# A change to a kernel

A Trainium2 kernel in raw Bass. Each change is traced through the code before it is run; then its result is given, and at the end why.

## The inputs

From the reference program:

~~~python
D_MODEL = 1024
BATCH = 1
SEQ = 256
DEPTH = 2
DEC_BATCH = 8
DEC_SEQ = 4
PAST_LEN = 2048
PAGE_SIZE = 128
N_MIXERS = 2
N_MLSTM_LAYERS = (DEPTH + 1) // 2
N_CMLP_LAYERS = DEPTH // 2
MLSTM_PROJ = 2
MLSTM_INNER = MLSTM_PROJ * D_MODEL
MLSTM_HEADS = 4
MLSTM_HEAD_DIM = MLSTM_INNER // MLSTM_HEADS
QKV_BLOCK = 4
N_QKV_BLOCKS = MLSTM_INNER // QKV_BLOCK
CONV_WIDTH = 4
MLSTM_CHUNK = 64
STAB_INIT = -1e30
CMLP_CHUNK = 128
CMLP_HIDDEN = 4 * D_MODEL
CMLP_HALF = CMLP_HIDDEN // 2
CMLP_GROUPS = 8
CMLP_GROUP_DIM = CMLP_HALF // CMLP_GROUPS
MOE_GROUPS = 4
MOE_EXPERTS_PER_GROUP = 8
MOE_TOP_GROUPS = 1
MOE_TOP_K = 2
MOE_HIDDEN = 512
kernel_name = 'mlstm_gmlp_hier_moe_decoder_step'
~~~

The reference program's inputs, by name, type and shape:

~~~text
x_prompt: float32 [1, 256, 1024]
x_sample: float32 [8, 4, 1024]
state_mlstm_C: float32 [1, 8, 4, 512, 512]
state_mlstm_n: float32 [1, 8, 4, 512]
state_mlstm_m: float32 [1, 8, 4]
state_mlstm_conv: float32 [1, 8, 3, 2048]
norm_mix: float32 [2, 1024]
norm_ffn: float32 [2, 1024]
norm_final: float32 [1024]
mlstm_w_up: float32 [1, 1024, 4096]
mlstm_conv_w: float32 [1, 4, 2048]
mlstm_conv_b: float32 [1, 2048]
mlstm_w_q: float32 [1, 512, 4, 4]
mlstm_w_k: float32 [1, 512, 4, 4]
mlstm_w_v: float32 [1, 512, 4, 4]
mlstm_w_ig: float32 [1, 6144, 4]
mlstm_b_ig: float32 [1, 4]
mlstm_w_fg: float32 [1, 6144, 4]
mlstm_b_fg: float32 [1, 4]
mlstm_skip: float32 [1, 2048]
mlstm_hn_w: float32 [1, 4, 512]
mlstm_w_down: float32 [1, 2048, 1024]
cmlp_w_in: float32 [1, 1024, 4096]
cmlp_b_in: float32 [1, 4096]
cmlp_ln_w: float32 [1, 2048]
cmlp_ln_b: float32 [1, 2048]
cmlp_w_s: float32 [1, 8, 128, 128]
cmlp_b_s: float32 [1, 8, 128]
cmlp_w_out: float32 [1, 2048, 1024]
cmlp_b_out: float32 [1, 1024]
moe_w_rg: float32 [2, 1024, 4]
moe_b_rg: float32 [2, 4]
moe_w_re: float32 [2, 4, 1024, 8]
moe_b_re: float32 [2, 4, 8]
moe_w_gate: float32 [2, 4, 8, 1024, 512]
moe_w_up: float32 [2, 4, 8, 1024, 512]
moe_w_down: float32 [2, 4, 8, 512, 1024]
~~~

## The kernel

This version passes the check below. Parts that the changes do not touch are left out, as marked.

~~~python
from contextlib import ExitStack
import concourse.bass as bass
from concourse import mybir
F32 = mybir.dt.float32
BF16 = mybir.dt.bfloat16
I32 = mybir.dt.int32
ALU = mybir.AluOpType
ACT = mybir.ActivationFunctionType
AX = mybir.AxisListType
P = 128
D = 1024
KD = D // P
NPROMPT = 256
NB = 8
SB = 4
NS = NB * SB
NT = NPROMPT + NS
TOK = [(0, 128), (128, 128), (256, NS)]
INNER = 2048
KI = INNER // P
H = 4
DH = INNER // H
MH = DH // P
XE = 3 + NPROMPT + NB * 7
XS = 3 + NPROMPT
KSCALE = DH ** -0.5
G = 4
EPG = 8
NE = G * EPG
F = 512
MF = F // P
CAP = 64
ROUNDS = -(-NT // CAP)
NSLOT = 2 * NT
SLOTS = NSLOT + CAP
CG = 8
PAGE = 4096
RING = 6
NEG = -1.0e30
ZLAG = 9
UPD = [(5, 6, 1, 2)[n % 4] for n in range(28)] + [5, 6, 5, 6]
UPD_BEFORE = [max([m for m in range(n) if UPD[m] == UPD[n]], default=None) for n in range(32)]
SPREAD = (1, 2, 3, 0)
EARLIER = 1024.0
def build(nc, A, O):
    with ExitStack() as ctx:
        def sb(name, shape, dt=F32):
            return ctx.enter_context(nc.sbuf_tensor(name, shape, dt))
        sems = {}
        def s(name):
            if name not in sems:
                sems[name] = ctx.enter_context(nc.semaphore("s_" + name))
            return sems[name]
        def at(t, off, *dims):
            n = 1
            for d in dims:
                n *= d
            v = t[:, off:off + n]
            if len(dims) == 1:
                return v
            if len(dims) == 2:
                return v.rearrange("p (a b) -> p a b", b=dims[1])
            return v.rearrange("p (a b c) -> p a b c", b=dims[1], c=dims[2])
        B = [ctx.enter_context(nc.psum_tensor(f"bank{i}", [P, 512], F32)) for i in range(8)]
# ... lines 65 to 68 left out
        before = sb("before", [P, P])
# ... lines 70 to 94 left out
        gfold = small[:, 50:58]
# ... lines 96 to 99 left out
        ring = sb("ring", [P, RING, PAGE])
# ... lines 101 to 107 left out
        xtok = at(arena, 9648, 3, D)
# ... lines 109 to 112 left out
        raw_vec = at(arena, 15792, 2, P)
# ... lines 114 to 116 left out
        z1 = at(high, 0, 2, DH)
# ... lines 118 to 124 left out
        notp = at(high, 3880, 4)
# ... lines 126 to 133 left out
        qz = at(high, 10048, MH, NT)
# ... lines 135 to 158 left out
        wsT = at(arena, 15360, CG, P)
        bsb = at(arena, 16384, CG, P)
        wsS = at(arena, 17408, CG, NS)
        rep = at(arena, 17664, 32)
        mixt = at(arena, 17696, NT)
        bnst = at(arena, 17984, 3, 4 * 6)
        mvc = at(arena, 18056, 3, 2)
        ytok = at(arena, 0, 3, D)
        V = {}
        vec_rows = [("norm_mix", 16), ("norm_ffn", 16), ("norm_final", 8), ("mlstm_conv_w", 64), ("mlstm_conv_b", 16),
                    ("cmlp_b_out", 8), ("mlstm_skip", 16), ("mlstm_hn_w", 16), ("cmlp_b_in", 32)]
# ... lines 170 to 173 left out
        def vec(name, k):
            return vecs[:, V[name] + k:V[name] + k + 1]
        NORM = [V["norm_mix"], V["norm_ffn"], V["norm_mix"] + 8, V["norm_ffn"] + 8, V["norm_final"]]
        place = {}
        count = [0] * RING
        for key, slots in (("up", [0, 1, 2, 0]), ("C", [(4 + p) % 3 for p in range(16)]), ("z", [2, 0, 1, 3]),
                           ("down", [4, 5, 3, 4]), ("in", [0, 1, 2, 3, 4, 5, 0, 1]), ("out", [2, 3, 4, 5])):
            for j, slot in enumerate(slots):
                count[slot] += 2 if key == "C" else 1
                place[key, j] = (slot, 16 * count[slot])
        def page(key, j):
            return ring[:, place[key, j][0], :]
        def landed(eng, key, j):
            slot, n = place[key, j]
            eng.wait_ge(s(f"page_landed{slot}"), n)
        def expert_pages(j):
            return (ring[:, 2 * j, :].rearrange("p (k f) -> p k f", k=KD),
                    ring[:, 2 * j + 1, :].rearrange("p (k f) -> p k f", k=KD),
                    ring[:, 4 + j, :].rearrange("p (k f) -> p k f", k=MF))
        def state(t, p, n):
            h, b = p // 4, 2 * (p % 4) + n
            return t[0, b, h].rearrange("(i p) v -> p i v", p=P)
        def cview(p, n):
            return page("C", p)[:, 2048 * n:2048 * n + 2048].rearrange("p (i v) -> p i v", v=DH)
        def sample_view(t):
            return t[:, XS:XE].rearrange("p (b x) -> p b x", x=7)
        block = ctx.enter_context(nc.Block())
        @block.sync
        def _(sp):
            def load(key, j, src, dst=None):
                slot, _ = place[key, j]
                sp.dma_start(page(key, j) if dst is None else dst, src).then_inc(s(f"page_landed{slot}"), 16)
            w_up = A["mlstm_w_up"][0].rearrange("(k p) n -> p k n", p=P)
            w_dn = A["mlstm_w_down"][0].rearrange("(k p) n -> p k n", p=P)
            w_in = A["cmlp_w_in"][0].rearrange("(k p) n -> p k n", p=P)
            w_out = A["cmlp_w_out"][0].rearrange("(k p) n -> p k n", p=P)
            def k8(v):
                return v.rearrange("p (k n) -> p k n", k=KD)
            def k16(v):
                return v.rearrange("p (k n) -> p k n", k=KI)
            def load_state(p):
                for n in range(2):
                    load("C", p, state(A["state_mlstm_C"], p, n), cview(p, n))
            for j, (t0, n) in enumerate(TOK):
                src = A["x_prompt"][0, t0:t0 + n, :] if j < 2 else A["x_sample"].rearrange("b s n -> (b s) n")
                sp.dma_start(xtok[0:n, j, :], src).then_inc(s("x_landed"), 16)
            for name, n in vec_rows:
                c0 = V[name]
                half, r0 = (0, c0) if c0 < 128 else (1, c0 - 128)
                a = A[name]
                flat = a if len(a.shape) == 1 else a.rearrange({2: "a b -> (a b)", 3: "a b c -> (a b c)"}[len(a.shape)])
                sp.dma_start(raw_vec[r0:r0 + n, half, :], flat.rearrange("(r p) -> r p", p=P)) \
                    .then_inc(s("vec_landed"), 16)
            def load_z(j):
                load("z", j, w_up[:, :, 2048 + 512 * j:2560 + 512 * j], k8(page("z", j)))
            for j in range(3):
                load("up", j, w_up[:, :, 512 * j:512 * j + 512], k8(page("up", j)))
            sp.wait_ge(s("xm_mm"), 4)
            load("up", 3, w_up[:, :, 1536:2048], k8(page("up", 3)))
            for p in range(2):
                sp.wait_ge(s("xm_mm"), 4 * (p + 2))
                load_state(p)
            sp.wait_ge(s("xm_mm"), 16)
            load_state(2)
            for p in range(16):
                sp.wait_ge(s(f"c_stored{p % 3}"), 32 * (p // 3 + 1))
                if p + 3 < 16:
                    load_state(p + 3)
                else:
                    load_z(p - 13)
            sp.wait_ge(s("num_mm"), 2 * H)
            for i in range(2):
                sp.wait_ge(s(f"cp_stored{i}"), 16 * 8)
# ... lines 247 to 254 left out
            def experts(L, base):
# ... lines 256 to 262 left out
                def turn(it, pair):
                    (g0, u0, d0), (g1, u1, d1) = expert_pages(0), expert_pages(1)
                    for slot, (dst, src, used) in enumerate((
                            (g0, gate, "gu_mm0"), (u0, up, "gu_mm0"), (g1, gate, "gu_mm1"), (u1, up, "gu_mm1"),
                            (d0, down, "y_mm"), (d1, down, "y_mm"))):
                        j = slot // 2 if slot < 4 else slot - 4
                        if slot in before_loop:
                            sp.wait_ge(s(before_loop[slot][0]), before_loop[slot][1])
                        sp.wait_ge(s(used), it)
                        sp.dma_start(dst, src[bass.ds(L * NE + 2 * pair + j, 1)].rearrange("a p k f -> p (a k) f")) \
                            .then_inc(s(f"expert_landed{slot}"), 16)
                with sp.Fori(0, 15) as i:
                    turn(i + base, i)
# ... lines 276 to 310 left out
            def link(ins):
                chain[0] += 1
                ins.then_inc(s("pool_chain"), 1)
                pool.wait_ge(s("pool_chain"), chain[0])
            def keep(t, pattern, base, mult, fill=0.0, op=ALU.is_ge):
                return pool.affine_select(out=t, in_=t, compare_op=op, fill=fill, base=base,
                                          pattern=pattern, channel_multiplier=mult)
# ... lines 318 to 386 left out
        def _(act):
            ld = [0]
            def get(dst, src):
                act.dma_start(dst, src, allow_slow_non_contiguous=True).then_inc(s("raw_landed"), 16)
# ... lines 391 to 404 left out
            def square(k):
                act.activation(hT[:, k, :], xT[:, k, :], ACT.Square).then_inc(s("sq"), 1)
            def norm(n, x_sem=None, x_before=0):
                if x_sem:
                    for k in range(KD):
                        act.wait_ge(s(x_sem), x_before + k + 1)
                        square(k)
                act.wait_ge(s("ss"), n + 1)
                act.activation(stdv, B[7][:, 0:NT], ACT.Sqrt, bias=eps6, scale=1.0 / D).then_inc(s("std"), 1)
# ... lines 414 to 456 left out
            for j, (_, n) in enumerate(TOK):
# ... lines 458 to 460 left out
                act.activation(tm[0:n, j, 8:12], b[:, 96:100], ACT.Exp).then_inc(s("tm"), 1)
            act.activation(decn[:], B[3][0:NB, 0:H], ACT.Exp).then_inc(s("tm"), 1)
            act.wait_ge(s("tm"), 10)
            for h in range(H):
# ... lines 465 to 480 left out
                for n in range(4):
                    act.wait_ge(s("spread_mm"), 4 * h + n + 1)
                    if n < 2 and h > 0:
                        act.wait_ge(s("parts"), 4 * h)
                    elif n >= 2:
                        act.wait_ge(s("parts"), 4 * h + n - 1)
                    act.activation(y16[:, n % 2, :], B[SPREAD[n]][:, :], ACT.Copy).then_inc(s("y1"), 1)
                def prompt_state_out(i):
                    n = MH * h + i
                    act.wait_ge(s("cp_mm"), n + 1)
                    if n >= 2:
                        act.wait_ge(s(f"cp_stored{i % 2}"), 16 * (n // 2))
                    act.activation(cst[:, i % 2, :], B[(0, 7)[i % 2]][:, :], ACT.Copy).then_inc(s("cp_out"), 1)
                    act.wait_ge(s("cp_out"), n + 1)
                    act.dma_start(O["C_p"][0, 0, h, 128 * i:128 * i + 128, :], cst[:, i % 2, :]) \
                        .then_inc(s(f"cp_stored{i % 2}"), 16)
                def states_out(p):
                    act.wait_ge(s("c_new"), 8 * (p + 1))
                    for n in range(2):
                        act.dma_start(state(O["C_s"], p, n), cview(p, n)).then_inc(s(f"c_stored{p % 3}"), 16)
                prompt_state_out(0)
                states_out(4 * h)
                prompt_state_out(1)
                prompt_state_out(2)
                states_out(4 * h + 1)
                prompt_state_out(3)
                states_out(4 * h + 2)
                act.wait_ge(s("np_mm"), h + 1)
                if h > 0:
                    act.wait_ge(s("np_stored"), 16 * h)
                act.activation(nst[:], B[0][0:1, :], ACT.Copy).then_inc(s("np_out"), 1)
                act.wait_ge(s("c_mm"), 32 * (h + 1))
                act.activation(snum, B[4][:, :], ACT.Copy).then_inc(s("snum"), 1)
                act.wait_ge(s("np_out"), h + 1)
                act.dma_start(O["n_p"][0, :, h, :], nst[:]).then_inc(s("np_stored"), 16)
                states_out(4 * h + 3)
                act.wait_ge(s("rden"), 2 * h + 1)
                for j in range(2):
                    act.activation(hhp[h][:, j, :], B[1 + j][:, :], ACT.Copy, scale=rden[:, j:j + 1]) \
# ... lines 520 to 523 left out
            for m in range(KI):
                act.wait_ge(s("z_mm"), m + 1)
                act.activation(zs[:, m, :], B[m % 4][:, 0:NT], ACT.Silu).then_inc(s("zs"), 1)
                if m == 3:
                    act.wait_ge(s("mv"), 12)
                    act.activation(mvsd, mvsd, ACT.Sqrt, bias=eps5).then_inc(s("hsd"), 1)
            def moe(L, base):
                norm(1 + 2 * L, ("down_add", "out_add")[L])
                for n in range(6):
                    j, c = divmod(n, 2)
                    t = TOK[j][1]
                    act.wait_ge(s("htok_mm"), 6 * L + n + 1)
                    act.activation(htok[0:t, j, 512 * c:512 * c + 512], B[n][0:t, :], ACT.Copy) \
                        .then_inc(s("htok"), 1)
                act.wait_ge(s("router_dve"), 3 * L + 1)
                act.activation(rt[:, 320:332], rt[:, 300:312], ACT.Exp).then_inc(s("router_act"), 1)
                act.wait_ge(s("router_dve"), 3 * L + 2)
                act.activation(rt[:, 343:346], rt[:, 340:343], ACT.Exp).then_inc(s("router_act"), 1)
                for n in range(1, 16, 2):
                    c, m = divmod(n, 8)
                    act.wait_ge(s("gather_mm"), 16 * L + n + 1)
                    act.activation(xsT[:, m, NT * c:NT * c + NT], B[n % 6][:, 0:NT], ACT.Copy) \
                        .then_inc(s("xs_a"), 1)
                act.wait_ge(s("table"), L + 1)
                rounds = act.value_load(table[0:1, ROUNDS * NE + 1:ROUNDS * NE + 2], min_val=1, max_val=ROUNDS)
                with act.Fori(0, rounds * 16) as i:
                    it = i + base
                    for j in range(2):
                        act.wait_ge(s(f"gu_mm{j}"), it + 1)
                        act.activation(sg[CAP:P, j, :], B[j][0:CAP, :], ACT.Silu).then_inc(s(f"sg{j}"), 1)
                    act.wait_ge(s("y_mm"), it + 1)
                    act.wait_ge(s("scatter_mm"), it * KD)
                    for c in range(2):
                        act.activation(ysb[:, F * c:F * c + F], B[2 + c][:, :], ACT.Copy).then_inc(s("y_out"), 1)
                last = act.value_load(table[0:1, ROUNDS * NE + 2:ROUNDS * NE + 3], min_val=0, max_val=ROUNDS * 16)
                return base + rounds * 16, base + last
            turns, last = moe(0, 0)
            norm(2, "moe_add", last * KD)
            for m in range(2 * KI):
# ... lines 563 to 565 left out
                    .then_inc(s("gelu"), 1)
                if m == KI + 3:
                    for j, (_, n) in enumerate(TOK):
                        act.wait_ge(s("vstat"), j + 1)
                        act.activation(mvc[0:n, j, 1:2], mvc[0:n, j, 1:2], ACT.Sqrt, bias=eps5[0:n]) \
                            .then_inc(s("vsd"), 1)
            _, last = moe(1, turns)
            norm(4, "moe_add", last * KD)
            for n in range(6):
                j, c = divmod(n, 2)
                t = TOK[j][1]
                act.wait_ge(s("y_tr"), n + 1)
                act.activation(ytok[0:t, j, 512 * c:512 * c + 512], B[n][0:t, :], ACT.Copy).then_inc(s("y_ready"), 1)
        @block.tensor
        def _(pe):
            mm, tr = pe.matmul, pe.transpose
            def sum_squares(n, k):
                pe.wait_ge(s("sq"), KD * n + k + 1)
                ins = mm(B[7][:, 0:NT], ones[:], hT[:, k, :], start=(k == 0), stop=(k == KD - 1),
                         skip_group_check=True)
                if k == KD - 1:
                    ins.then_inc(s("ss"), 1)
            pe.wait_ge(s("consts"), 1)
            pe.wait_ge(s("x_landed"), 48)
            for k in range(KD):
                if k >= 2:
                    pe.wait_ge(s("xT"), k - 1)
                for j, (t0, n) in enumerate(TOK):
                    ins = tr(B[k % 2][:, t0:t0 + n], xtok[0:n, j, 128 * k:128 * k + 128], ident[0:n, 0:n])
                ins.then_inc(s("x_tr"), 1)
            pe.wait_ge(s("vec_landed"), 16 * len(vec_rows))
            tr(B[2][:, 0:128], raw_vec[:, 0, :], ident[:])
            tr(B[2][:, 128:192], raw_vec[0:64, 1, :], ident[0:64, 0:64]).then_inc(s("raw_tr"), 1)
            pe.wait_ge(s("consts"), 2)
            for k in range(KD):
# ... lines 601 to 639 left out
            def normed(n):
                return lambda k: pe.wait_ge(s("h_norm"), KD * n + k + 1)
            def squares_behind(n):
                def after(m):
                    if m > 0:
                        sum_squares(n, m - 1)
                    if m == KD - 1:
                        sum_squares(n, m)
                return after
            dense("up", 4, 4, 512, KD, lambda k: hT[:, k, :], "xm_mm", lambda m: pe.wait_ge(s("xm_out"), 3 * m + 3),
                  first=normed(0), after=lambda m: pe.wait_ge(s("raw_out"), 2) if m == 0 else None)
            pe.wait_ge(s("raw_out"), 5)
            def gate_part(m):
                pe.wait_ge(s("q_out"), m + 1)
                pe.wait_ge(s("k_out"), m + 1)
                pe.wait_ge(s("v_out"), m + 1)
                for n, src in enumerate((qT[:, m, :], kT[:, m, :], vtr[:, m % 2, :])):
                    ins = mm(B[6][32 * n:32 * n + 8, 0:NT], wif[:, 16 * n + m, :], src,
                             start=(m == 0), stop=(m == KI - 1), skip_group_check=True)
                ins.then_inc(s("gate_part"), 1)
# ... lines 660 to 673 left out
                    gate_part(m - 1)
            gate_part(KI - 1)
            pe.wait_ge(s("gates_act"), 1)
            pe.wait_ge(s("gfold"), 1)
            mm(B[0][0:4, 0:NT], gfold[0:96, 0:4], gt[0:96, 0, :], start=True, stop=True)
            mm(B[1][0:4, 0:NT], gfold[0:96, 4:8], gt[0:96, 0, :], start=True, stop=True).then_inc(s("gates_pe"), 1)
            pe.wait_ge(s("q_out"), KI)
            pe.wait_ge(s("k_out"), KI)
# ... lines 682 to 689 left out
            def values_by_token(h):
                for j, (t0, t) in enumerate(TOK):
                    for i in range(MH):
                        m = MH * h + i
                        lhs = xe[:, m, 3 + t0:3 + t0 + t] if j < 2 else xms[:, m, :]
                        ins = mm(B[4 + j][0:t, 128 * i:128 * i + 128], lhs, bd[:, 2, m, :], start=True, stop=True)
                ins.then_inc(s("v_mm"), 1)
            def scores(h):
                for i in range(MH):
                    mm(B[7][:, 0:256], kT[:, MH * h + i, 0:128], qT[:, MH * h + i, 0:256],
                       start=(i == 0), stop=(i == MH - 1))
                for i in range(MH):
                    mm(B[7][:, 256:384], kT[:, MH * h + i, 128:256], qT[:, MH * h + i, 128:256],
                       start=(i == 0), stop=(i == MH - 1))
                for i in range(MH):
                    ins = mm(B[7][0:NS, 384:416], kT[:, MH * h + i, 256:288], qT[:, MH * h + i, 256:288],
                             start=(i == 0), stop=(i == MH - 1))
                ins.then_inc(s("st_mm"), 1)
# ... lines 708 to 711 left out
            for j, (t0, n) in enumerate(TOK):
                tr(B[2][0:n, 128 * j:128 * j + 128], rows[:, t0:t0 + n], ident[:])
            tr(B[3][0:NB, 0:H], catA[0:4, NT:NT + 8], ident[0:4, 0:4]).then_inc(s("gates_pe"), 1)
            pe.wait_ge(s("tm"), 10)
            pe.wait_ge(s("part_masks"), 1)
            for h in range(H):
                if h > 0:
                    pe.wait_ge(s("np_out"), h)
# ... lines 720 to 728 left out
                if h > 0:
                    pe.wait_ge(s("c_new"), 32 * h)
                    pe.wait_ge(s("hh"), 3 * h)
                    values_by_token(h)
# ... lines 733 to 739 left out
                def prompt_state(i, bank):
                    for j in range(2):
                        ins = mm(B[bank][:, :], wk[:, j, 128 * i:128 * i + 128], vtok[:, j, :],
                                 start=(j == 0), stop=(j == 1))
                    ins.then_inc(s("cp_mm"), 1)
                def between(b):
                    if b == 0 and h > 0:
                        scores(h)
                    elif b == 1:
                        pe.wait_ge(s("z1"), 4 * (h + 1))
                        prompt_state(0, 0)
                    elif b == 2:
                        pe.wait_ge(s("stw"), 3 * h + 3)
# ... lines 753 to 765 left out
                    elif b == 7:
                        pe.wait_ge(s("c_new"), 32 * h + 28)
                        mm(B[1][:, :], stw[:, 0:128], vtok[:, 0, :], start=True, stop=True)
                        mm(B[2][:, :], stw[:, 128:256], vtok[:, 0, :], start=True, stop=False)
# ... lines 770 to 772 left out
                        mm(B[3][:, 1:2], stw[:, 256:384], ones[:, 0:1], start=False, stop=True) \
                            .then_inc(s("num_mm"), 1)
                pe.wait_ge(s("qz"), 2 * h + 1)
                for b in range(NB):
                    p = 4 * h + b // 2
                    if b % 2 == 0:
                        landed(pe, "C", p)
                    cpage = page("C", p).rearrange("p (c v) -> p c v", v=DH)
                    for i in range(MH):
                        mm(B[4][NS * i:NS * i + NS, :], qz[:, i, NS * b:NS * b + NS], cpage[:, MH * (b % 2) + i, :],
                           start=(b == 0), stop=(b == NB - 1), skip_group_check=True)
                    if b % 4 == 0:
                        pe.wait_ge(s("parts"), 4 * h + 2 + b // 2)
                    g = 32 * (b % 4)
                    for i in range(MH):
                        n = MH * b + i
                        if UPD_BEFORE[n] is not None:
                            pe.wait_ge(s("c_new"), 32 * h + UPD_BEFORE[n] + 1)
                        mm(B[UPD[n]][:, :], wk8[g:g + 32, b // 4, 128 * i:128 * i + 128], v8[g:g + 32, b // 4, :],
                           start=True, stop=True).then_inc(s("c_mm"), 1)
                    between(b)
                pe.wait_ge(s("rden"), 2 * h + 1)
                mm(B[3][0:NS, 2:3], stw[0:NS, 384:416], ones[0:NS, 0:1], start=True, stop=False)
                pe.wait_ge(s("qz"), 2 * h + 2)
                for i in range(MH):
                    mm(B[3][0:NS, 2:3], ew[:, 32 * i:32 * i + 32], ones[:, 0:1], start=False, stop=(i == MH - 1))
# ... lines 799 to 802 left out
            pe.wait_ge(s("hh"), 3 * H)
            pe.wait_ge(s("c_new"), 32 * H)
            pe.wait_ge(s("np_out"), H)
            pe.wait_ge(s("ns_out"), H)
            def hidden(m):
                h, i = divmod(m, MH)
                pe.wait_ge(s("hn"), 3 * h + 3)
                if m >= 2:
                    pe.wait_ge(s("y_in"), m - 1)
                for j, (t0, n) in enumerate(TOK):
                    src = hhp[h][:, j, 128 * i:128 * i + 128] if j < 2 else hhs[h][0:NS, 128 * i:128 * i + 128]
                    ins = tr(B[4 + m % 2][:, t0:t0 + n], src, ident[0:n, 0:n])
                ins.then_inc(s("hn_tr"), 1)
# ... lines 816 to 913 left out
            def v_by_token(m):
                c = (m - 5) // 4
                if m == 5:
                    pe.wait_ge(s("ws_landed"), 16)
                    for g in range(CG):
                        ins = tr(B[4 + g // 4][:, 128 * (g % 4):128 * (g % 4) + 128], raw_ws[:, g, :], ident[:])
                        if g % 4 == 3:
                            ins.then_inc(s("ws_tr"), 1)
                    pe.wait_ge(s("ws_out"), 2)
                if m in (5, 9, 13, 17):
# ... lines 924 to 932 left out
                  first=normed(2), after=v_by_token)
            pe.wait_ge(s("vtk"), 12)
            pe.wait_ge(s("ws_masked"), 1)
            pe.wait_ge(s("rep"), 1)
            mm(B[4][0:NS, 0:CG * SB], rep[0:4, :], wsT[0:4, :, 0:SB], start=True, stop=True).then_inc(s("wsS_mm"), 1)
            pe.wait_ge(s("wsS"), 1)
            pe.wait_ge(s("v_norm"), 3)
            for m in range(KI):
                if m >= 4:
# ... lines 942 to 951 left out
            for n in range(6):
# ... lines 953 to 955 left out
                    if j == 0:
                        normed(4)(4 * c + k)
                    ins = tr(B[n][0:t, 128 * k:128 * k + 128], hT[:, 4 * c + k, t0:t0 + t], ident[:])
                ins.then_inc(s("y_tr"), 1)
        @block.vector
        def _(dve):
            chain = [0]
            def link(ins):
                chain[0] += 1
                ins.then_inc(s("dve_chain"), 1)
                dve.wait_ge(s("dve_chain"), chain[0])
            tt, ts, stt, copy = dve.tensor_tensor, dve.tensor_scalar, dve.scalar_tensor_tensor, dve.tensor_copy
            def norm(n):
                dve.wait_ge(s("std"), n + 1)
                link(dve.reciprocal(rstd, stdv))
                for k in range(KD):
                    stt(hT[:, k, :], xT[:, k, :], vecs[:, NORM[n] + k:NORM[n] + k + 1], rstd, ALU.mult, ALU.mult) \
                        .then_inc(s("h_norm"), 1)
            def raw_copies(n, copies):
                dve.wait_ge(s("raw_tr"), n)
                for dst, src in copies:
                    ins = copy(dst, src)
                ins.then_inc(s("raw_out"), 1)
# ... lines 979 to 991 left out
            dve.wait_ge(s("raw_out"), 5)
            dve.wait_ge(s("consts"), 6)
            dve.tensor_reduce(gfold, ident[:, 0:96].rearrange("p (g c) -> p c g", g=3)[:, 0:8, :], AX.X, ALU.add) \
                .then_inc(s("gfold"), 1)
            W = XE - 3
            for m in range(KI):
                dve.wait_ge(s("xm_out"), 3 * m + 3)
# ... lines 999 to 1044 left out
            tt(rows[96:100, NPROMPT:NT].rearrange(bs, s=SB), gt[0:4, 7, NPROMPT:NT].rearrange(bs, s=SB),
               Alast.unsqueeze(2).to_broadcast([4, NB, SB]), ALU.subtract).then_inc(s("gates_dve"), 1)
            for half in range(2):
                copy(spread[0:NS, half, :].rearrange("p (b c s) -> p b c s", b=4, c=8),
# ... lines 1049 to 1054 left out
            link(dve.tensor_reduce(notp[:, 3:4], prod[:, 2:6:3], AX.X, ALU.add))
            link(dve.tensor_reduce(notp[:, 2:3], prod[:, 1:8:3], AX.X, ALU.add))
            link(tt(notp[:, 2:3], notp[:, 2:3], notp[:, 3:4], ALU.add))
            ts(notp, notp, -1.0, None, ALU.mult).then_inc(s("part_masks"), 1)
            dve.wait_ge(s("part_masks"), 1)
            dve.wait_ge(s("tm"), 10)
            for h in range(H):
                dve.wait_ge(s("k_mm"), h + 1)
# ... lines 1063 to 1072 left out
                for i in range(MH):
                    ins = tt(qi[:, i], q[:, i], ib, ALU.mult)
                ins.then_inc(s("qz"), 1)
                if h == 0:
                    dve.wait_ge(s("cv_stored"), 32)
                def parts(n):
                    dst = (wk8, v8)[n % 2]
                    f = notp[:, 2 * (n % 2):2 * (n % 2) + 2]
                    y, z = y16[:, n % 2, :], z1[:, n % 2, :]
                    dve.wait_ge(s("y1"), 4 * h + n + 1)
                    stt(z, y, f[:, 0:1], B[SPREAD[n]][:, :], ALU.mult, ALU.add).then_inc(s("z1"), 1)
                    dve.wait_ge(s("z1"), 4 * h + n + 1)
                    link(copy(y, z))
                    stt(dst[:, n // 2, :], y, f[:, 1:2], z, ALU.mult, ALU.add).then_inc(s("parts"), 1)
                    dve.wait_ge(s("parts"), 4 * h + n + 1)
                def scores_and_normaliser():
                    dve.wait_ge(s("st_mm"), h + 1)
                    dve.wait_ge(s("e_masked"), 3 * h + 3)
                    for p, c0, c1 in ((P, 0, 256), (P, 256, 384), (NS, 384, 416)):
                        stt(stw[0:p, c0:c1], B[7][0:p, c0:c1], KSCALE, ew[0:p, c0:c1], ALU.mult, ALU.mult) \
                            .then_inc(s("stw"), 1)
                    dve.wait_ge(s("stw"), 3 * h + 3)
                    dve.wait_ge(s("qz"), 2 * h + 1)
                    npr = ew[:, 0:128].rearrange("p (i b s) -> p i b s", i=MH, s=SB)
                    for i in range(MH):
                        ins = tt(npr[:, i], qi[:, i],
                                 nT[:, i, h:32:H].unsqueeze(2).to_broadcast([P, NB, SB]), ALU.mult)
                    ins.then_inc(s("qz"), 1)
                def prompt_denominators():
                    dve.wait_ge(s("num_mm"), 2 * h + 1)
                    for j in range(2):
                        link(ts(dden[:, j:j + 1], B[3][:, j:j + 1], -1.0, None, ALU.mult))
                        link(stt(dden[:, j:j + 1], dden[:, j:j + 1], tm[:, j, 4 + h:5 + h], B[3][:, j:j + 1],
                                 ALU.max, ALU.max))
                    dve.reciprocal(rden[:, 0:2], dden[:, 0:2]).then_inc(s("rden"), 1)
                parts(0)
                parts(1)
                for b in range(NB):
                    cpage = page("C", 4 * h + b // 2).rearrange("p (c v) -> p c v", v=DH)
                    for i in range(MH):
                        c = cpage[:, MH * (b % 2) + i, :]
                        n = (NB * h + b) * MH + i
                        dve.wait_ge(s("c_mm"), n + 1)
                        stt(c, c, decb[:, h, b:b + 1], B[UPD[MH * b + i]][:, :], ALU.mult, ALU.add).then_inc(s("c_new"), 1)
                    if b == 0:
                        parts(2)
# ... lines 1119 to 1130 left out
            def hh(h, j):
                return hhp[h][:, j, :] if j < 2 else hhs[h][0:NS]
            dve.wait_ge(s("hh"), 3 * H)
            mean = rstd[:, 0:12]
            for h in range(H):
                for j, (_, n) in enumerate(TOK):
                    c = 3 * h + j
                    link(dve.bn_stats(lnst[0:n], hh(h, j)))
                    link(dve.bn_aggr(stdv[0:n, 2 * c:2 * c + 2], lnst[0:n]))
                    copy(mvsd[0:n, c:c + 1], stdv[0:n, 2 * c + 1:2 * c + 2]).then_inc(s("mv"), 1)
            dve.wait_ge(s("hsd"), 1)
            link(dve.reciprocal(mean, mvsd))
            for h in range(H):
# ... lines 1144 to 1164 left out
                def v3(o, n):
                    return rt[:, o:o + 3 * n].rearrange("p (j e) -> p j e", j=3)
                def bc(t, n):
                    return t.unsqueeze(2).to_broadcast([P, 3, n])
                def bj(t, n):
                    return t.unsqueeze(1).to_broadcast([P, 3, n])
# ... lines 1171 to 1196 left out
                def first_max(out, val, vmax, idx, n):
                    link(dve.tensor_reduce(vmax, val, AX.X, ALU.max))
                    link(tt(out, val, bc(vmax, n), ALU.is_equal))
                    k = key[:, :, 0:n]
                    link(stt(k, out, -EARLIER, idx, ALU.mult, ALU.add))
                    link(dve.tensor_reduce(rmin, k, AX.X, ALU.min))
                    link(tt(out, k, bc(rmin, n), ALU.is_equal))
# ... lines 1204 to 1251 left out
                    dve.tensor_reduce(slotw[:, 3 * n:3 * n + 3], tmp3, AX.X, ALU.add).then_inc(s("slots"), 1)
# ... lines 1253 to 1278 left out
                def fetch(n, j):
                    o = dve.value_load(table[0:1, bass.ds(n, 1)], min_val=0, max_val=NSLOT)
                    copy(xcx[:, j, :].rearrange("p (k c) -> p k c", k=KD), xsT[:, :, bass.ds(o, CAP)]) \
                        .then_inc(s(f"xcx{j}"), 1)
# ... lines 1283 to 1307 left out
            for n in range(2):
                dve.wait_ge(s("ws_tr"), n + 1)
                copy(wsT[:, 4 * n:4 * n + 4, :], B[4 + n][:, :].rearrange("p (g t) -> p g t", g=4)) \
                    .then_inc(s("ws_out"), 1)
            dve.wait_ge(s("consts"), 1)
            copy(rep[0:4, :].rearrange("p (b s) -> p b s", s=SB), ident[0:4, 0:4].unsqueeze(1).to_broadcast([4, NB, SB])) \
                .then_inc(s("rep"), 1)
            for n in range(12):
                c, j = divmod(n, 3)
                t = TOK[j][1]
                dve.wait_ge(s("vtok_mm"), n + 1)
                copy(vtk[0:t, j, 512 * c:512 * c + 512], B[4 + n % 4][0:t, :]).then_inc(s("vtk"), 1)
                dve.wait_ge(s("vtk"), n + 1)
                link(dve.bn_stats(bnst[0:t, j, 6 * c:6 * c + 6], vtk[0:t, j, 512 * c:512 * c + 512]))
                if c == 3:
                    dve.bn_aggr(mvc[0:t, j, :], bnst[0:t, j, :]).then_inc(s("vstat"), 1)
            dve.wait_ge(s("ln_landed"), 32)
            for j, (_, n) in enumerate(TOK):
                dve.wait_ge(s("vsd"), j + 1)
                link(dve.reciprocal(mvc[0:n, j, 1:2], mvc[0:n, j, 1:2]))
                link(ts(vtk[0:n, j, :], vtk[0:n, j, :], mvc[0:n, j, 0:1], mvc[0:n, j, 1:2], ALU.subtract, ALU.mult))
                link(tt(vtk[0:n, j, :], vtk[0:n, j, :], lnwb[0:n, 0, :], ALU.mult))
                tt(vtk[0:n, j, :], vtk[0:n, j, :], lnwb[0:n, 1, :], ALU.add).then_inc(s("v_norm"), 1)
            dve.wait_ge(s("wsS_mm"), 1)
            tt(wsS[0:NS].rearrange("p g (b t) -> p g b t", t=SB),
               B[4][0:NS, 0:CG * SB].rearrange("p (g t) -> p g t", t=SB).unsqueeze(2).to_broadcast([NS, CG, NB, SB]),
               bmask[0:NS, 0:NB].unsqueeze(1).unsqueeze(3).to_broadcast([NS, CG, NB, SB]), ALU.mult) \
                .then_inc(s("wsS"), 1)
            dve.wait_ge(s("bs_landed"), 16)
            for m in range(KI):
                g = m // 2
# ... lines 1339 to 1353 left out
def sample_view_all(xe, first=0):
    return xe[:, :, XS:XE].rearrange("p m (b x) -> p m b x", x=7)[:, :, :, first:first + 3]
_INS = ["x_prompt", "x_sample", "state_mlstm_C", "state_mlstm_n", "state_mlstm_m", "state_mlstm_conv",
# ... lines 1357 to 1360 left out
_OUTS = [("y_p", (1, NPROMPT, D)), ("y_s", (NB, SB, D)), ("C_p", (1, 1, H, DH, DH)), ("n_p", (1, 1, H, DH)),
         ("m_p", (1, 1, H)), ("conv_p", (1, 1, 3, INNER)), ("C_s", (1, NB, H, DH, DH)), ("n_s", (1, NB, H, DH)),
         ("m_s", (1, NB, H)), ("conv_s", (1, NB, 3, INNER)), ("v_s", (1, NB, SB, INNER))]
def kernel(**inputs):
# ... lines 1365 to 1369 left out
    arrays, ins, outs = {}, {}, {}
    for name in _INS:
        a = _np.ascontiguousarray(inputs[name])
        arrays[f"in_{name}"] = a
        ins[name] = nc.dram_tensor(f"in_{name}", a.shape, _mybir.dt.from_np(a.dtype), kind="ExternalInput").ap()
    for name, shape in _OUTS:
        outs[name] = nc.dram_tensor(f"out_{name}", shape, F32, kind="ExternalOutput").ap()
# ... lines 1377 to 1380 left out
~~~

## The check

Each version is built for the chip and then run in the instruction-level simulator with its race detector on. The run must end, and the outputs must be finite and agree with the reference within bounds. A version can fail by a data race, a semaphore race, a deadlock, NaN or inf, wrong values, a read of memory that it has not written, or a refusal by the build. The simulator fills memory that was never written with NaN and refuses most reads of bytes that still belong to an earlier tile.

## Change 1, to the kernel above

~~~diff
--- before.py
+++ after.py
@@ -176,10 +176,10 @@
         NORM = [V["norm_mix"], V["norm_ffn"], V["norm_mix"] + 8, V["norm_ffn"] + 8, V["norm_final"]]
         place = {}
         count = [0] * RING
-        for key, slots in (("up", [0, 1, 2, 0]), ("C", [(4 + p) % 3 for p in range(16)]), ("z", [2, 0, 1, 3]),
+        for key, slots in (("up", [0, 1, 2, 0]), ("z", [2, 0, 1, 3]),
                            ("down", [4, 5, 3, 4]), ("in", [0, 1, 2, 3, 4, 5, 0, 1]), ("out", [2, 3, 4, 5])):
             for j, slot in enumerate(slots):
-                count[slot] += 2 if key == "C" else 1
+                count[slot] += 1
                 place[key, j] = (slot, 16 * count[slot])
         def page(key, j):
             return ring[:, place[key, j][0], :]
@@ -190,11 +190,11 @@
             return (ring[:, 2 * j, :].rearrange("p (k f) -> p k f", k=KD),
                     ring[:, 2 * j + 1, :].rearrange("p (k f) -> p k f", k=KD),
                     ring[:, 4 + j, :].rearrange("p (k f) -> p k f", k=MF))
-        def state(t, p, n):
-            h, b = p // 4, 2 * (p % 4) + n
-            return t[0, b, h].rearrange("(i p) v -> p i v", p=P)
-        def cview(p, n):
-            return page("C", p)[:, 2048 * n:2048 * n + 2048].rearrange("p (i v) -> p i v", v=DH)
+        def state(t, q):
+            return t[0, q % NB, q // NB].rearrange("(i p) v -> p i v", p=P)
+        def cview(q):
+            o = PAGE // 2 * (q % 2)
+            return ring[:, ((2 + q) % 6) // 2, o:o + PAGE // 2].rearrange("p (i v) -> p i v", v=DH)
         def sample_view(t):
             return t[:, XS:XE].rearrange("p (b x) -> p b x", x=7)
         block = ctx.enter_context(nc.Block())
@@ -211,36 +211,28 @@
                 return v.rearrange("p (k n) -> p k n", k=KD)
             def k16(v):
                 return v.rearrange("p (k n) -> p k n", k=KI)
-            def load_state(p):
-                for n in range(2):
-                    load("C", p, state(A["state_mlstm_C"], p, n), cview(p, n))
-            for j, (t0, n) in enumerate(TOK):
-                src = A["x_prompt"][0, t0:t0 + n, :] if j < 2 else A["x_sample"].rearrange("b s n -> (b s) n")
-                sp.dma_start(xtok[0:n, j, :], src).then_inc(s("x_landed"), 16)
-            for name, n in vec_rows:
-                c0 = V[name]
-                half, r0 = (0, c0) if c0 < 128 else (1, c0 - 128)
-                a = A[name]
-                flat = a if len(a.shape) == 1 else a.rearrange({2: "a b -> (a b)", 3: "a b c -> (a b c)"}[len(a.shape)])
-                sp.dma_start(raw_vec[r0:r0 + n, half, :], flat.rearrange("(r p) -> r p", p=P)) \
-                    .then_inc(s("vec_landed"), 16)
+            def load_state(q):
+                sp.dma_start(cview(q), state(A["state_mlstm_C"], q)).then_inc(s(f"c_landed{q % 6}"), 16)
             def load_z(j):
                 load("z", j, w_up[:, :, 2048 + 512 * j:2560 + 512 * j], k8(page("z", j)))
             for j in range(3):
                 load("up", j, w_up[:, :, 512 * j:512 * j + 512], k8(page("up", j)))
             sp.wait_ge(s("xm_mm"), 4)
             load("up", 3, w_up[:, :, 1536:2048], k8(page("up", 3)))
-            for p in range(2):
-                sp.wait_ge(s("xm_mm"), 4 * (p + 2))
-                load_state(p)
-            sp.wait_ge(s("xm_mm"), 16)
-            load_state(2)
-            for p in range(16):
-                sp.wait_ge(s(f"c_stored{p % 3}"), 32 * (p // 3 + 1))
-                if p + 3 < 16:
-                    load_state(p + 3)
-                else:
-                    load_z(p - 13)
+            for q in range(6):
+                sp.wait_ge(s("xm_mm"), 4 * (q // 2 + 2))
+                load_state(q)
+            for q in range(NB * H + 1):
+                if q < NB * H:
+                    sp.wait_ge(s("c_new"), MH * (q + 1))
+                    sp.dma_start(state(O["C_s"], q), cview(q)).then_inc(s(f"c_stored{q % 2}"), 16)
+                if q > 0:
+                    r = q - 1
+                    sp.wait_ge(s(f"c_stored{r % 2}"), 16 * (r // 2 + 1))
+                    if r + 6 < NB * H:
+                        load_state(r + 6)
+                    elif r % 2 == 1:
+                        load_z((r - 27) // 2)
             sp.wait_ge(s("num_mm"), 2 * H)
             for i in range(2):
                 sp.wait_ge(s(f"cp_stored{i}"), 16 * 8)
@@ -481,9 +473,9 @@
                 for n in range(4):
                     act.wait_ge(s("spread_mm"), 4 * h + n + 1)
                     if n < 2 and h > 0:
-                        act.wait_ge(s("parts"), 4 * h)
+                        act.wait_ge(s("parts"), 8 * h)
                     elif n >= 2:
-                        act.wait_ge(s("parts"), 4 * h + n - 1)
+                        act.wait_ge(s("parts"), 8 * h + 2 * (n - 1))
                     act.activation(y16[:, n % 2, :], B[SPREAD[n]][:, :], ACT.Copy).then_inc(s("y1"), 1)
                 def prompt_state_out(i):
                     n = MH * h + i
@@ -494,17 +486,10 @@
                     act.wait_ge(s("cp_out"), n + 1)
                     act.dma_start(O["C_p"][0, 0, h, 128 * i:128 * i + 128, :], cst[:, i % 2, :]) \
                         .then_inc(s(f"cp_stored{i % 2}"), 16)
-                def states_out(p):
-                    act.wait_ge(s("c_new"), 8 * (p + 1))
-                    for n in range(2):
-                        act.dma_start(state(O["C_s"], p, n), cview(p, n)).then_inc(s(f"c_stored{p % 3}"), 16)
                 prompt_state_out(0)
-                states_out(4 * h)
                 prompt_state_out(1)
                 prompt_state_out(2)
-                states_out(4 * h + 1)
                 prompt_state_out(3)
-                states_out(4 * h + 2)
                 act.wait_ge(s("np_mm"), h + 1)
                 if h > 0:
                     act.wait_ge(s("np_stored"), 16 * h)
@@ -513,7 +498,6 @@
                 act.activation(snum, B[4][:, :], ACT.Copy).then_inc(s("snum"), 1)
                 act.wait_ge(s("np_out"), h + 1)
                 act.dma_start(O["n_p"][0, :, h, :], nst[:]).then_inc(s("np_stored"), 16)
-                states_out(4 * h + 3)
                 act.wait_ge(s("rden"), 2 * h + 1)
                 for j in range(2):
                     act.activation(hhp[h][:, j, :], B[1 + j][:, :], ACT.Copy, scale=rden[:, j:j + 1]) \
@@ -566,15 +550,15 @@
                     .then_inc(s("gelu"), 1)
                 if m == KI + 3:
                     for j, (_, n) in enumerate(TOK):
-                        act.wait_ge(s("vstat"), j + 1)
+                        act.wait_ge(s("mv"), 12 + j + 1)
                         act.activation(mvc[0:n, j, 1:2], mvc[0:n, j, 1:2], ACT.Sqrt, bias=eps5[0:n]) \
-                            .then_inc(s("vsd"), 1)
+                            .then_inc(s("hsd"), 1)
             _, last = moe(1, turns)
             norm(4, "moe_add", last * KD)
             for n in range(6):
                 j, c = divmod(n, 2)
                 t = TOK[j][1]
-                act.wait_ge(s("y_tr"), n + 1)
+                act.wait_ge(s("x_tr"), KD + n + 1)
                 act.activation(ytok[0:t, j, 512 * c:512 * c + 512], B[n][0:t, :], ACT.Copy).then_inc(s("y_ready"), 1)
         @block.tensor
         def _(pe):
@@ -674,7 +658,7 @@
                     gate_part(m - 1)
             gate_part(KI - 1)
             pe.wait_ge(s("gates_act"), 1)
-            pe.wait_ge(s("gfold"), 1)
+            pe.wait_ge(s("masks"), 1)
             mm(B[0][0:4, 0:NT], gfold[0:96, 0:4], gt[0:96, 0, :], start=True, stop=True)
             mm(B[1][0:4, 0:NT], gfold[0:96, 4:8], gt[0:96, 0, :], start=True, stop=True).then_inc(s("gates_pe"), 1)
             pe.wait_ge(s("q_out"), KI)
@@ -713,7 +697,7 @@
                 tr(B[2][0:n, 128 * j:128 * j + 128], rows[:, t0:t0 + n], ident[:])
             tr(B[3][0:NB, 0:H], catA[0:4, NT:NT + 8], ident[0:4, 0:4]).then_inc(s("gates_pe"), 1)
             pe.wait_ge(s("tm"), 10)
-            pe.wait_ge(s("part_masks"), 1)
+            pe.wait_ge(s("masks"), 2)
             for h in range(H):
                 if h > 0:
                     pe.wait_ge(s("np_out"), h)
@@ -746,7 +730,7 @@
                     if b == 0 and h > 0:
                         scores(h)
                     elif b == 1:
-                        pe.wait_ge(s("z1"), 4 * (h + 1))
+                        pe.wait_ge(s("parts"), 8 * h + 7)
                         prompt_state(0, 0)
                     elif b == 2:
                         pe.wait_ge(s("stw"), 3 * h + 3)
@@ -774,15 +758,13 @@
                             .then_inc(s("num_mm"), 1)
                 pe.wait_ge(s("qz"), 2 * h + 1)
                 for b in range(NB):
-                    p = 4 * h + b // 2
-                    if b % 2 == 0:
-                        landed(pe, "C", p)
-                    cpage = page("C", p).rearrange("p (c v) -> p c v", v=DH)
+                    q = NB * h + b
+                    pe.wait_ge(s(f"c_landed{q % 6}"), 16 * (q // 6 + 1))
                     for i in range(MH):
-                        mm(B[4][NS * i:NS * i + NS, :], qz[:, i, NS * b:NS * b + NS], cpage[:, MH * (b % 2) + i, :],
+                        mm(B[4][NS * i:NS * i + NS, :], qz[:, i, NS * b:NS * b + NS], cview(q)[:, i, :],
                            start=(b == 0), stop=(b == NB - 1), skip_group_check=True)
                     if b % 4 == 0:
-                        pe.wait_ge(s("parts"), 4 * h + 2 + b // 2)
+                        pe.wait_ge(s("parts"), 8 * h + 4 + b)
                     g = 32 * (b % 4)
                     for i in range(MH):
                         n = MH * b + i
@@ -933,9 +915,9 @@
                   first=normed(2), after=v_by_token)
             pe.wait_ge(s("vtk"), 12)
             pe.wait_ge(s("ws_masked"), 1)
-            pe.wait_ge(s("rep"), 1)
-            mm(B[4][0:NS, 0:CG * SB], rep[0:4, :], wsT[0:4, :, 0:SB], start=True, stop=True).then_inc(s("wsS_mm"), 1)
-            pe.wait_ge(s("wsS"), 1)
+            pe.wait_ge(s("masks"), 3)
+            mm(B[4][0:NS, 0:CG * SB], rep[0:4, :], wsT[0:4, :, 0:SB], start=True, stop=True).then_inc(s("ws_tr"), 1)
+            pe.wait_ge(s("masks"), 4)
             pe.wait_ge(s("v_norm"), 3)
             for m in range(KI):
                 if m >= 4:
@@ -956,7 +938,7 @@
                     if j == 0:
                         normed(4)(4 * c + k)
                     ins = tr(B[n][0:t, 128 * k:128 * k + 128], hT[:, 4 * c + k, t0:t0 + t], ident[:])
-                ins.then_inc(s("y_tr"), 1)
+                ins.then_inc(s("x_tr"), 1)
         @block.vector
         def _(dve):
             chain = [0]
@@ -992,7 +974,7 @@
             dve.wait_ge(s("raw_out"), 5)
             dve.wait_ge(s("consts"), 6)
             dve.tensor_reduce(gfold, ident[:, 0:96].rearrange("p (g c) -> p c g", g=3)[:, 0:8, :], AX.X, ALU.add) \
-                .then_inc(s("gfold"), 1)
+                .then_inc(s("masks"), 1)
             W = XE - 3
             for m in range(KI):
                 dve.wait_ge(s("xm_out"), 3 * m + 3)
@@ -1055,8 +1037,8 @@
             link(dve.tensor_reduce(notp[:, 3:4], prod[:, 2:6:3], AX.X, ALU.add))
             link(dve.tensor_reduce(notp[:, 2:3], prod[:, 1:8:3], AX.X, ALU.add))
             link(tt(notp[:, 2:3], notp[:, 2:3], notp[:, 3:4], ALU.add))
-            ts(notp, notp, -1.0, None, ALU.mult).then_inc(s("part_masks"), 1)
-            dve.wait_ge(s("part_masks"), 1)
+            ts(notp, notp, -1.0, None, ALU.mult).then_inc(s("masks"), 1)
+            dve.wait_ge(s("masks"), 2)
             dve.wait_ge(s("tm"), 10)
             for h in range(H):
                 dve.wait_ge(s("k_mm"), h + 1)
@@ -1080,11 +1062,11 @@
                     f = notp[:, 2 * (n % 2):2 * (n % 2) + 2]
                     y, z = y16[:, n % 2, :], z1[:, n % 2, :]
                     dve.wait_ge(s("y1"), 4 * h + n + 1)
-                    stt(z, y, f[:, 0:1], B[SPREAD[n]][:, :], ALU.mult, ALU.add).then_inc(s("z1"), 1)
-                    dve.wait_ge(s("z1"), 4 * h + n + 1)
+                    stt(z, y, f[:, 0:1], B[SPREAD[n]][:, :], ALU.mult, ALU.add).then_inc(s("parts"), 1)
+                    dve.wait_ge(s("parts"), 8 * h + 2 * n + 1)
                     link(copy(y, z))
                     stt(dst[:, n // 2, :], y, f[:, 1:2], z, ALU.mult, ALU.add).then_inc(s("parts"), 1)
-                    dve.wait_ge(s("parts"), 4 * h + n + 1)
+                    dve.wait_ge(s("parts"), 8 * h + 2 * n + 2)
                 def scores_and_normaliser():
                     dve.wait_ge(s("st_mm"), h + 1)
                     dve.wait_ge(s("e_masked"), 3 * h + 3)
@@ -1108,9 +1090,8 @@
                 parts(0)
                 parts(1)
                 for b in range(NB):
-                    cpage = page("C", 4 * h + b // 2).rearrange("p (c v) -> p c v", v=DH)
                     for i in range(MH):
-                        c = cpage[:, MH * (b % 2) + i, :]
+                        c = cview(NB * h + b)[:, i, :]
                         n = (NB * h + b) * MH + i
                         dve.wait_ge(s("c_mm"), n + 1)
                         stt(c, c, decb[:, h, b:b + 1], B[UPD[MH * b + i]][:, :], ALU.mult, ALU.add).then_inc(s("c_new"), 1)
@@ -1311,7 +1292,7 @@
                     .then_inc(s("ws_out"), 1)
             dve.wait_ge(s("consts"), 1)
             copy(rep[0:4, :].rearrange("p (b s) -> p b s", s=SB), ident[0:4, 0:4].unsqueeze(1).to_broadcast([4, NB, SB])) \
-                .then_inc(s("rep"), 1)
+                .then_inc(s("masks"), 1)
             for n in range(12):
                 c, j = divmod(n, 3)
                 t = TOK[j][1]
@@ -1320,19 +1301,19 @@
                 dve.wait_ge(s("vtk"), n + 1)
                 link(dve.bn_stats(bnst[0:t, j, 6 * c:6 * c + 6], vtk[0:t, j, 512 * c:512 * c + 512]))
                 if c == 3:
-                    dve.bn_aggr(mvc[0:t, j, :], bnst[0:t, j, :]).then_inc(s("vstat"), 1)
+                    dve.bn_aggr(mvc[0:t, j, :], bnst[0:t, j, :]).then_inc(s("mv"), 1)
             dve.wait_ge(s("ln_landed"), 32)
             for j, (_, n) in enumerate(TOK):
-                dve.wait_ge(s("vsd"), j + 1)
+                dve.wait_ge(s("hsd"), 1 + j + 1)
                 link(dve.reciprocal(mvc[0:n, j, 1:2], mvc[0:n, j, 1:2]))
                 link(ts(vtk[0:n, j, :], vtk[0:n, j, :], mvc[0:n, j, 0:1], mvc[0:n, j, 1:2], ALU.subtract, ALU.mult))
                 link(tt(vtk[0:n, j, :], vtk[0:n, j, :], lnwb[0:n, 0, :], ALU.mult))
                 tt(vtk[0:n, j, :], vtk[0:n, j, :], lnwb[0:n, 1, :], ALU.add).then_inc(s("v_norm"), 1)
-            dve.wait_ge(s("wsS_mm"), 1)
+            dve.wait_ge(s("ws_tr"), 3)
             tt(wsS[0:NS].rearrange("p g (b t) -> p g b t", t=SB),
                B[4][0:NS, 0:CG * SB].rearrange("p (g t) -> p g t", t=SB).unsqueeze(2).to_broadcast([NS, CG, NB, SB]),
                bmask[0:NS, 0:NB].unsqueeze(1).unsqueeze(3).to_broadcast([NS, CG, NB, SB]), ALU.mult) \
-                .then_inc(s("wsS"), 1)
+                .then_inc(s("masks"), 1)
             dve.wait_ge(s("bs_landed"), 16)
             for m in range(KI):
                 g = m // 2
~~~

### Trace

1. Hunks in order.
 - `place`: the "C" key goes; every load counts 1; ring slots 0-3 and `page_landed0..3` are touched.
 - `state` and `cview` take one index `q`; `cview(q)` is a half page of 2048 floats in slots 0-2.
 - SP: `load_state(q)` on `c_landed{q % 6}`; the `x_landed` loop and the `vec_landed` loop are deleted; the C_s stores move here on `c_stored{q % 2}`; `load_z` moves with them.
 - ACT: `parts` thresholds double; `states_out` goes; `vstat`, `vsd`, `y_tr` become `mv`, `hsd`, `x_tr`.
 - PE: `gfold`, `part_masks`, `rep`, `wsS` become `masks` 1 to 4; `z1` becomes `parts`; `c_landed` replaces `landed(pe, "C", p)`; `wsS_mm` becomes `ws_tr`; `y_tr` becomes `x_tr`.
 - DVE: the matching increments and waits, and `cview` in the update.

2. Page counts. `up` on slots 0,1,2,0 gives counts 16,16,16,32. `z` on 2,0,1,3 gives 32 on slot 2, 48 on slot 0, 32 on slot 1, 16 on slot 3. State loads no longer increment `page_landed`, and `load` gives 16 each, so later keys follow the same table. The counts agree.

3. `cview`. q=0: (2 % 6)//2 = 1, first half of slot 1. q=1: slot 1, second half. q=2,3: slot 2. q=4,5: (6 % 6)//2 = 0, slot 0. q=6: 8 % 6 = 2, slot 1 again, first half. So q and q+6 share bytes, and parity picks the half correctly. A half holds 4 x 512 = 2048 floats, and MH = 4 matches. `q % NB` and `q // NB` give sample and head, as PE's `q = NB * h + b` does.

4. First state loads against the up weights. q=0 waits `xm_mm` 8 for slot 1 (up 1 ends at 8), q=2 waits 12 for slot 2, q=4 waits 16 for slot 0, whose second use is up 3. Each wait covers the readers of its slot.

5. State turn. For r = 0 SP waits `c_new` 4, stores q=0, then stores q=1 after `c_new` 8, waits `c_stored0` 16, and loads q=6 on `c_landed0`. For r = 25 it waits `c_stored1` 16 x 13, and loads q=31. For r = 27, 29, 31 it loads z 0, 1, 2 into slots 2, 0, 1. q=26 and 27 sit in slot 2 (28 % 6 = 4, 29 % 6 = 5), so z 0 overwrites stored bytes; r=26 was waited for one trip earlier. At r = 29 slot 0 holds q=28, 29, and at r = 31 slot 1 holds q=30, 31. `c_new` is waited before each store and DVE's update follows `c_mm`, but does it follow the numerator matmuls on the same page? PE issues those before the `c_mm` matmul, and the skill page on TensorE states that matmuls complete in program order. That closes it. One semaphore for two stores: `c_stored0` has q and q+2 in flight? Store q+2 is issued after the wait on r = q, because the loop waits for r = q - 1 right after each store. Not mixed.

6. `c_landed`. PE waits 16 * (q // 6 + 1). q=0: 16; q=6: 32; q=31: slot 1, 16 * 6 = 96, with loads q = 1, 7, 13, 19, 25, 31, six of them. It agrees.

7. `parts`. Each call adds 2, four calls give 8 per head. Call n has z at 8h+2n+1 and the result at 8h+2n+2, as the DVE waits read. ACT n=2 waits 8h+2, the end of call 0, and n=3 waits 8h+4, the end of call 1. PE b=0 waits 8h+4, b=4 waits 8h+8. The former z1 wait of 4(h+1) becomes 8h+7, the z of call 3. All increments come from one engine, and DVE waits on each before going on, so no later increment can stand in.

8. `masks`: gfold 1, part masks 2, rep 3, wsS 4, all from DVE in that order. rep's PE wait of 3 and the `masks` 4 wait come in order. `ws_tr`: the transposes give 1, 2; the wsS matmul gives 3; DVE waits 3. `mv`: 12 from heads, then 13 to 15; ACT waits 12 + j + 1. `hsd`: 1, then 2 to 4; DVE waits 1 + j + 1. `x_tr`: KD = 8 at the start, then 9 to 14; ACT waits KD + n + 1. Renames are consistent.

9. The deleted SP loops. Before, they held `sp.dma_start(xtok[0:n, j, :], src).then_inc(s("x_landed"), 16)` for three entries of TOK, and one `vec_landed` load for each of the nine `vec_rows`. Who issues them now? The added lines of that hunk are `load_state`, then at once `load_z` and the up loads. No added line in any hunk contains `x_landed`, `vec_landed`, `xtok` or `raw_vec`.

10. Do the consumers remain? PE still starts with `pe.wait_ge(s("x_landed"), 48)`, followed by `tr(B[k % 2][:, t0:t0 + n], xtok[0:n, j, ...], ident[0:n, 0:n])`. Later it keeps `pe.wait_ge(s("vec_landed"), 16 * len(vec_rows))`, that is 144. Could a left-out line raise them? The removed three loads gave 3 x 16 = 48, the exact threshold, and nine gave 144, also exact; an extra source would have made those waits pass early in the passing version. Left-out lines are unchanged by the diff. ACT's `get` increments `raw_landed`, a different name. So `x_landed` stays at 0.

11. What follows from 0. PE blocks at its second wait, before any transpose. `x_tr` never rises, `xm_mm` never rises, since the `dense("up", ...)` call sits behind this point. SP issues the three up loads and stops at `sp.wait_ge(s("xm_mm"), 4)`. ACT and DVE reach waits that depend on PE output, such as `x_tr` or `raw_tr`. Nothing else can increment `x_landed`. The unwritten `xtok` is never read, because the wait stands before the read, so NaN does not come first.

12. Other faults ahead of it? Everything issued before the stop is the up loads, constants and raw loads, all unchanged.

13. Weighing: the rearranged state streaming and the merged semaphores trace clean. The missing input loads leave `x_landed` at 0 against 48 on every schedule, at the start of PE's stream. The forecast is that the run does not end, with PE waiting for ever on `x_landed` and the other engines behind it.

Verdict before the run: it deadlocks (chance of passing: 3 in 100).

### Result

The version deadlocked.

~~~text
DeadlockException: Deadlock detected!
simulate(): machine quiescent with 65 timeline(s) still parked — deadlock:
  core 0 I-1387: parked on SemWait { wait: SyncWait { sync_type: semaphore, id: 212, ant_name: Some("s_x_landed"), wait_mode: sem_ge_imm, wait_value: Some(48), wait_reg: None }, receive_overhead_ns: 29 }
  core 0 I-1408: parked on Devi
~~~

## Trying a fix

Steps 9 to 11 found this fault: `s_x_landed` is parked at the 48 of PE's wait, and its three loads are deleted. The nine `vec_landed` loads, whose 144 PE awaits next, went with them and need restoring too. The message is cut at I-1408.

~~~diff
--- before.py
+++ after.py
@@ -214,4 +214,14 @@
             def load_state(q):
                 sp.dma_start(cview(q), state(A["state_mlstm_C"], q)).then_inc(s(f"c_landed{q % 6}"), 16)
+            for j, (t0, n) in enumerate(TOK):
+                src = A["x_prompt"][0, t0:t0 + n, :] if j < 2 else A["x_sample"].rearrange("b s n -> (b s) n")
+                sp.dma_start(xtok[0:n, j, :], src).then_inc(s("x_landed"), 16)
+            for name, n in vec_rows:
+                c0 = V[name]
+                half, r0 = (0, c0) if c0 < 128 else (1, c0 - 128)
+                a = A[name]
+                flat = a if len(a.shape) == 1 else a.rearrange({2: "a b -> (a b)", 3: "a b c -> (a b c)"}[len(a.shape)])
+                sp.dma_start(raw_vec[r0:r0 + n, half, :], flat.rearrange("(r p) -> r p", p=P)) \
+                    .then_inc(s("vec_landed"), 16)
             def load_z(j):
                 load("z", j, w_up[:, :, 2048 + 512 * j:2560 + 512 * j], k8(page("z", j)))
~~~

Three loads give `x_landed` 48 and nine give `vec_landed` 144, both issued before SP's first wait, so PE can start. The half-page streaming and the merged semaphores stay as changed; their printed counts agree. They have not yet run past the deadlock, so the risk is a fault it hid: an ordering that ACT's former `c_new` waits in `states_out` supplied, or a left-out wait on a renamed semaphore. The printed waits seem to cover both. Chance of passing: 90 in 100.

The patched version passed the check.

The run confirms that the lost loads were the fault and that the rest of change 1 passes this check with them back; it was not run on a chip. The patch cures the fault: the bytes and the counts both return, and nothing of the change is given up. The vector loop was not tested alone. The cause says "whose 144 PE awaits next", but `pe.wait_ge(s("xT"), k - 1)` stands between for `k >= 2`. It also says that the printed waits "seem to cover both" risks; no printed line can rule out a left-out wait on a renamed semaphore, so for that risk only the run counts.

## Why change 1 failed

The rule that decides: a `wait_ge` for a value above 0 passes only once increments reach its value, so deleting the only source of a count leaves every such wait on it standing. It comes from the code and the message. Before the change, SP's two load loops, issued ahead of its first wait, brought `x_landed` to 48 and `vec_landed` to 144.

A chip would likely hang too: the Trainium skill's page on debugging hangs lists an unsatisfiable semaphore wait as a cause of kernel hangs. Not run on a chip.

The trace in hindsight. The forecast was right. Steps 9 to 11 decided it.

Step 1 counts slot 3 and `page_landed3` among what the change to `place` touches; the removed key "C" used slots 0 to 2 only, and the count of slot 3 stays as it was. Step 5 holds: trip q+1 stores q+1 and then waits for r = q, so store q+2 follows that wait. Step 9 misdescribes its hunk where it says that the added lines "are `load_state`, then at once `load_z` and the up loads": `load_z` and the up loads are unchanged lines, and the hunk also adds the two loops over `q`. Its finding that no added line issues the lost loads is right. Step 10 says that PE "still starts with" the `x_landed` wait; `pe.wait_ge(s("consts"), 1)` stands before it, as step 11's "second wait" has it.

Step 10's argument that an extra source "would have made those waits pass early" rests on left-out lines, and it does not exclude a source ordered after the wait; the message settles that doubt for `x_landed`, since the wait never met its value. The patched version keeps the streaming and the merged semaphores and passes, which bears out what steps 2 to 8 conclude under this check.

To carry over. When a diff removes lines that increment semaphores, list each of those semaphores and check, for each wait still standing on it, that the kept and added lines together bring the count to its value.
